# A change to a kernel

A Trainium2 kernel in Tile. Each change is traced through the code before it is run; then its result is given, and at the end why.

## The inputs

From the reference program:

~~~python
D_MODEL = 1024
BATCH = 1
SEQ = 1024
DEPTH = 1
GRID_W = 64
D_MIX = D_MODEL
EPS = 1e-6
CONV_W = 256
CONV_K = 3
NA_HEADS = 4
NA_DH = 64
NA_W = NA_HEADS * NA_DH
NA_KH = 8
NA_KW = 16
GDN_HEADS = 4
GDN_DK = 128
GDN_DV = 128
GDN_W = GDN_HEADS * GDN_DV
GDN_CONV_K = 3
GDN_CHUNK = 64
GDN_QKV = 2 * GDN_HEADS * GDN_DK + GDN_W
IN_SPLITS = (CONV_W, CONV_W, CONV_W, NA_W, NA_W, NA_W, GDN_QKV, GDN_W, 2 * GDN_HEADS, 2 * GDN_HEADS)
D_IN = 3 * CONV_W + 3 * NA_W + GDN_QKV + GDN_W + 4 * GDN_HEADS
N_GROUPS = 4
EXPERTS_PER_GROUP = 8
N_EXPERTS = N_GROUPS * EXPERTS_PER_GROUP
TOP_K = 2
D_EXPERT = 512
MOE_BLOCK = 256
kernel_name = "hybrid_parallel_conv_na_gdn_hmoe_encoder"
~~~

The reference program's inputs, by name, type and shape:

~~~text
x: float32 [1, 1024, 1024]
c: float32 [1, 1024]
norm_mix_w: float32 [1, 1024]
norm_ffn_w: float32 [1, 1024]
w_ada: float32 [1, 1024, 6144]
b_ada: float32 [1, 6144]
w_in: float32 [1, 1024, 3600]
conv_a_w: float32 [1, 3, 256]
na_rpb: float32 [1, 4, 15, 31]
gdn_conv_w: float32 [1, 3, 1536]
gdn_a_log: float32 [1, 2, 4]
gdn_dt_bias: float32 [1, 2, 4]
gdn_norm_w: float32 [1, 128]
w_out: float32 [1, 1024, 1024]
router_group_w: float32 [1, 1024, 4]
router_group_b: float32 [1, 4]
router_expert_w: float32 [1, 1024, 32]
router_expert_b: float32 [1, 32]
expert_w1: float32 [1, 32, 1024, 512]
expert_w3: float32 [1, 32, 1024, 512]
expert_w2: float32 [1, 32, 512, 1024]
final_norm_w: float32 [1024]
~~~

## The kernel

This version passes the check below. Parts that the changes do not touch are left out, as marked.

~~~python
from contextlib import ExitStack
import numpy as np
import concourse.bass as bass
import concourse.tile as tile
from concourse import mybir
F32 = mybir.dt.float32
F32R = mybir.dt.float32r
I32 = mybir.dt.int32
AF = mybir.ActivationFunctionType
OP = mybir.AluOpType
AX = mybir.AxisListType
PSUM = bass.MemoryType.PSUM
P = 128
T = 1024
# ... lines 15 to 30 left out
def _body(ctx, tc, nc, I, O):
    pe, act, dve, pool, sp = nc.tensor, nc.scalar, nc.vector, nc.gpsimd, nc.sync
# ... lines 33 to 43 left out
    M = {n: ident if not i else masks[:, i - 1] if i < 4 else emasks[:, i - 4] for i, n in enumerate(MASKS)}
# ... lines 45 to 47 left out
    def split(hi, lo, src):
        return act.copy(hi, src), dve.tensor_sub(lo, src, hi.bitcast(F32))
    half = const.tile([P, 8], F32, name="half")
    dve.memset(half, -0.5)
    dram = ctx.enter_context(tc.tile_pool(name="dram", bufs=1, space=bass.MemoryType.DRAM))
    def rsqrt_col(dst, src, scale, eps):
        n = src.shape[-1]
        t = small.tile([P, n], F32, name=f"rs{n}", tag=f"rs{n}")
        dve.tensor_scalar(t, src, scale, eps, op0=OP.mult, op1=OP.add)
# ... lines 57 to 75 left out
    qkv_d = dram.tile([12, P, T], F32, name="qkv_d")
# ... lines 77 to 98 left out
    def rounds(*threads, until=None):
        live = list(threads)
        left = list(threads if until is None else until)
        while left:
            for g in list(live):
                if next(g, live) is live:
# ... lines 105 to 111 left out
    def fast(g, n):
        for i, _ in enumerate(g):
# ... lines 114 to 128 left out
    def wload(kind, i, q=sp):
        src = win[kind][i]
        _, nk, n = src.shape
        w = wview(F32, "wr", nk, n)
        q.dma_start(w.rearrange("p k n -> p (k n)"), src.rearrange("p k n -> p (k n)"))
# ... lines 134 to 170 left out
    def x_turn(t, xn, xnT):
        for h in range(2):
# ... lines 173 to 175 left out
            act.copy(xnT[:, 4 * h:4 * h + 4, t % 4 * P:(t % 4 + 1) * P], pt)
# ... lines 177 to 193 left out
    for i in range(2):
        acc = st.tile([P, D], F32, name=f"acc{i}")
        for k in range(KT):
# ... lines 197 to 201 left out
            if i == 0 and k == 2:
                sp.dma_start(iota, I["iota"].to_broadcast([P, P]))
# ... lines 204 to 248 left out
    def tick():
        for g in list(behind):
            if next(g, behind) is behind:
# ... lines 252 to 301 left out
    def tok_first(ws, evac):
        n_ = ws[0][0].shape[-1]
        for ts in ((0, 1, 2), (3,), (4, 5, 6), (7,)):
            pss = [psm.tile([P, 512], F32, name="mm") for t in ts]
            for k in range(KT):
                wh, wl = ws[k // 4]
                for t, ps in zip(ts, pss):
                    for i, (a, b) in enumerate(((hl, wh), (hh, wl), (hh, wh))):
# ... lines 310 to 313 left out
    def zero_fill():
# ... lines 315 to 317 left out
        for c in range(NT):
            sp.dma_start(t_d[c].rearrange("a (p i f) -> (a p) i f", i=8, f=129), zt[:, None, :].to_broadcast([P, 8, 129]))
            yield
    def late_rows():
# ... lines 322 to 332 left out
        for n, (i, h, k, dst, nm) in enumerate(todo):
            c = slice(h * 512, (h + 1) * 512)
# ... lines 335 to 362 left out
    def gates():
        yield from _gates(nc, tc, I, lt, psl, M, ga_sb, par, asc, ones, g_d, ga_d, gb_d, cols, totc)
        for a in range(2):
            p = slice(64 * a, 64 * a + 64)
# ... lines 367 to 369 left out
    def evac_v(t, ps):
        act.copy(v_sb[:, t], ps[:, :256])
        dve.tensor_copy(ga_sb[:, t], ps[:, 256:272])
    def evac_q(hp, h, ps):
        c = slice(h * 512, (h + 1) * 512)
        for j in range(2):
            src = ps[64 * j:64 * j + 64]
            q = qs[2 * hp + j]
            act.activation(q[0:64, c], src, AF.Copy, scale=0.125)
            dve.scalar_tensor_tensor(q[64:128, c], src, 0.125, q[0:64, c].bitcast(F32),
                                     op0=OP.mult, op1=OP.subtract)
    def evac_k(hp, h, ps):
        c = slice(h * 512, (h + 1) * 512)
        for j in range(2):
            src = ps[64 * j:64 * j + 64]
            ka, kb = k1[2 * hp + j], k2[2 * hp + j]
            act.copy(ka[0:64, c], src)
            act.copy(ka[64:128, c], src)
            dve.tensor_sub(kb[0:64, c], src, ka[0:64, c].bitcast(F32))
            dve.tensor_sub(kb[64:128, c], src, ka[0:64, c].bitcast(F32))
    held = {}
# ... lines 391 to 399 left out
    def evac_gq(i, h, ps):
        x = padded(i) if h == 0 else held["x"]
        act.copy(x[:, 1 + h * 512:1 + (h + 1) * 512], ps)
        if h == 1:
# ... lines 404 to 408 left out
            sp.dma_start(qkv_d[i], t1)
    def evac_cc(m, h, ps):
        if h == 0:
            held["cc"] = gx.tile([P, T], F32, name="t1")
        act.copy(held["cc"][:, h * 512:(h + 1) * 512], ps)
# ... lines 414 to 418 left out
    def evac_cb(m, h, ps):
        c = slice(h * 512, (h + 1) * 512)
# ... lines 421 to 453 left out
    def na_scores(hp, b, j, bias, nb, psn):
        inner = 2 <= b <= 5
        nk = 576 if inner else 512
        kn = nk // 2
# ... lines 458 to 460 left out
        for g in range(2):
            kc = slice(rs * 64 + g * kn, rs * 64 + (g + 1) * kn)
            pe.matmul(s[:, g, :kn], qs[h][:, b * P:(b + 1) * P], k1[h][:, kc], start=True, stop=False)
            pe.matmul(s[:, g, :kn], qs[h][:, b * P:(b + 1) * P], k2[h][:, kc], start=False, stop=True)
        pv = nb.tile([P, 576], F32, name="pr")[:, :nk]
        nm = small.tile([P, 1], F32, name="nm")
        dve.tensor_tensor_reduce(out=pv.rearrange("p (a b) -> p a b", a=2), in0=s[:, :, :kn],
# ... lines 468 to 476 left out
    def na_thread(hp, nb, psn):
# ... lines 478 to 481 left out
        for it in todo + [None]:
# ... lines 483 to 487 left out
                cur = it, na_scores(hp, b, j, bias[j], nb, psn)
            yield
            if prev:
                (hp, b, j), (pv, nk, rs) = prev
                nch = (nk + P - 1) // P
                if j == 0:
                    po = psn.tile([P, 2, P], F32, name="po")
                pT = nb.tile([P, 5, P], F32, name="pT")
                pt = psn.tile([P, 4, P], F32, name="pt")
                for c in range(4):
                    pe.transpose(pt[:, c], pv[:, c * P:(c + 1) * P], ident)
                act.copy(pT[:, 0:4], pt)
                if nch == 5:
                    pe.transpose(po[:64, 1], pv[:, 512:576], ident)
                    act.copy(pT[:64, 4], po[:64, 1])
                yield
                for c in range(nch):
                    w = min(P, nk - c * P)
                    pe.matmul(po[64 * j:64 * j + 64, 0], v_sb[:w, rs // 2 + c, (2 * hp + j) * 64:(2 * hp + j + 1) * 64],
                              pT[:w, c], start=c == 0, stop=c == nch - 1)
                if j == 1:
                    yo = nb.tile([P, P], F32, name="yo")
                    act.copy(yo, po[:, 0])
                    sp.dma_start(yc_d[2 + hp, :, b * P:(b + 1) * P], yo)
            prev = cur
            yield
        na_done.append(hp)
    na_ready = []
    def begin(hp):
        def f(ws):
            while len(na_done) < hp:
                yield
            operands()
        return [], f
    def ready(hp):
        def f(ws):
            na_ready.append(hp)
            yield
        return [], f
    def p1():
        gq = [proj_feat(1536 + P * i, evac_gq, i) for i in range(12)]
        return proj(*(g for hp in range(2) for g in (begin(hp), *qk[hp], ready(hp), *gq[6 * hp:6 * hp + 6])))
    nb = nctx.enter_context(tc.tile_pool(name="nb", bufs=2, side="right"))
    psn = nctx.enter_context(tc.tile_pool(name="psn", bufs=1, space=PSUM, side="right"))
    behind += [gates(), zero_fill(), late_rows()]
    rounds(chain(p1(), every=2), chain(na_thread(0, nb, psn), na_thread(1, nb, psn)))
    while behind:
        tick()
    lctx.close()
    nctx.close()
    actx = ctx.enter_context(ExitStack())
    qctx = ctx.enter_context(ExitStack())
    g1p = qctx.enter_context(tc.tile_pool(name="g1p", bufs=1, side="right"))
    gq = qctx.enter_context(tc.tile_pool(name="gq", bufs=2, side="right"))
    psg = qctx.enter_context(tc.tile_pool(name="psg", bufs=2, space=PSUM, side="right"))
    gc = actx.enter_context(tc.tile_pool(name="gc", bufs=2))
    psc = actx.enter_context(tc.tile_pool(name="psc", bufs=3, space=PSUM))
    H4 = [P, 4, P]
    colv = cols.rearrange("p q (d h c) -> p q d h c", d=2, h=4)
    c2v = cc2.rearrange("p (u c) a -> p u c a", c=NT)
    gav, gbv = (x.rearrange("(u s) j -> u (s j)", s=16) for x in (ga_d, gb_d))
    def m4(n):
        return M[n][:, None, :].to_broadcast(H4)
    def b4(ap):
        return ap[:, :, None].to_broadcast(H4)
    def tr4(src, ps):
        p_ = ps.tile(H4, F32, name="g")
        for h in range(4):
            pe.transpose(p_[:, h], src[:, h], ident)
        return p_
    def mm4(lhsT, rhs, ps):
        p_ = ps.tile(H4, F32, name="g")
        for h in range(4):
            pe.matmul(p_[:, h], lhsT[:, h], rhs[:, h], start=True, stop=True)
        return p_
    def dense(ap):
        return bass.AP(tensor=ap.tensor, offset=ap.offset, ap=[[P, P], [HS, 4], [1, P]])
    def blocks(ap):
        return bass.AP(tensor=ap.tensor, offset=ap.offset, ap=[[16 * P + 16, 32], [P, 16], [1, 16]])
    def flat(t):
# ... lines 568 to 589 stand in the diff
        for h in range(4):
            act.activation(sq, pk[:, h], AF.Square, accum_out=ssk[:, h:h + 1])
        rk = small.tile([P, 4], F32, name="rk")
        rsqrt_col(rk, ssk, 1.0, EPS)
        kn = gq.tile(H4, F32, name="kn")
        dve.tensor_mul(kn, pk, b4(rk))
        sp.dma_start(w_d[c, 3], flat(kn))
        yield
        pq = tr4(f[:, 0:4], psg)
        for h in range(4):
            act.activation(sq, pq[:, h], AF.Square, accum_out=ssq[:, c, h:h + 1])
        yield
        vt = gq.tile(H4, F32, name="vt", bufs=1)
# ... lines 603 to 612 stand in the diff
        yield True
        X, L = R[:, 4:8], R[:, 0:4]
        dve.copy_predicated(L, ui4, X)
        dve.tensor_mul(L, mm4(kT, kT, psg), L)
        for h in range(4):
            dve.tensor_scalar_mul(X[:, h], L[:, h], colv[:, 1, 1, h, c:c + 1])
            dve.tensor_scalar_mul(L[:, h], L[:, h], colv[:, 1, 0, h, c:c + 1])
        dve.copy_predicated(L, ui4, X)
        sp.dma_start(dense(l_d[c, 0]), L)
        yield
        LT = R[:, 4:8]
        act.copy(LT, tr4(L, psg))
# ... lines 625 to 639 stand in the diff
        N = g1p.tile([P, 2, 16, 16], F32, name="N")
        for i, c in enumerate(cs):
            for a in range(2):
                sp.dma_start(N[32 * i:32 * i + 32, a], blocks(l_d[c, a]))
        W = g1p.tile([P, 2, 16, 16], F32, name="W")
        pool.memset(W, 0.0)
        Wf = W.rearrange("p a i j -> p a (i j)")
        pool.memset(Wf[:, :, 0:256:17], 1.0)
        pr = g1p.tile([P, 2, 15, 15], F32, name="prod")
        for i in range(1, 16):
            dve.tensor_tensor(pr[:, :, :i, :i], N[:, :, i, None, :i].to_broadcast([P, 2, i, i]),
                              W[:, :, :i, :i].rearrange("p a j c -> p a c j"), op=OP.mult)
            dve.tensor_reduce(W[:, :, i, :i], pr[:, :, :i, :i], axis=AX.X, op=OP.add)
            if i % 2:
                yield
        pool.memset(Wf[:, 1, 0:256:17], 0.0)
        Z = g1p.tile([P, 2, 16, 16], F32, name="Z")
        pool.tensor_add(Z[:, 0], W[:, 0], W[:, 1].rearrange("p i j -> p j i"))
        pool.tensor_add(Z[:, 1], W[:, 1], W[:, 0].rearrange("p i j -> p j i"))
        for i, c in enumerate(cs):
            for a in range(2):
                sp.dma_start(blocks(t_d[c, a]), Z[32 * i:32 * i + 32, a])
        done_b.update(cs)
        yield
    def prep_c(c):
        while c not in done_b:
            yield
        LT = gc.tile(H4, F32, name="LT")
        sp.dma_start(LT, dense(l_d[c, 1]))
        TT = gc.tile([P, 2, 4, P], F32, name="TT")
        for a in range(2):
            sp.dma_start(TT[:, a], dense(t_d[c, a]))
        yield
        for s in (16, 32, 64):
            BT = gc.tile(H4, F32, name="BT")
            D1 = gc.tile(H4, F32, name="D1")
            D2 = gc.tile(H4, F32, name="D2")
            pool.tensor_mul(BT, LT, m4(f"b{s}"))
            dve.tensor_mul(D1, TT[:, 0], m4(f"m{s}"))
            pool.tensor_mul(D2, TT[:, 1], m4(f"m{s}"))
            yield
            Y = gc.tile(H4, F32, name="Y")
            act.copy(Y, mm4(BT, D1, psc))
            yield
            if s < 64:
                dve.tensor_add(TT[:, 0], mm4(D2, Y, psc), TT[:, 0])
            dve.tensor_add(TT[:, 1], mm4(Y, D2, psc), TT[:, 1])
            yield
        for d, n in ((0, "ui"), (1, "li"))[::1 if c < 4 else -1]:
            to = gc.tile(H4, F32, name="to")
            for h in range(4):
                dve.scalar_tensor_tensor(to[:, h], TT[:, 1, h], colv[:, 2, d, h, c:c + 1], M[n], op0=OP.mult, op1=OP.mult)
            sp.dma_start(w_d[c, d], flat(to))
# ... lines 693 to 706 stand in the diff
    C = P
    mo = ctx.enter_context(tc.tile_pool(name="mo", bufs=1, side="right"))
    run = mo.tile([P, E], F32, name="run")
    dve.memset(run, 0.0)
    tab = mo.tile([P, 2, E], F32, name="tab")
    dve.memset(tab, 0.0)
    pos = mo.tile([P, 2, NT], F32, name="pos")
    eid = mo.tile([P, NT, 2], F32, name="eid")
    slot = mo.tile([P, NT, 2, 2], F32, name="slot")
    ix = mo.tile([P, E], I32, name="ix")
    nov = mo.tile([P, E], F32, name="nov")
    oend = mo.tile([P, E], F32, name="oend")
    novi = mo.tile([1, 1], I32, name="novi")
    bt = mo.tile([P, 1], F32, name="bt")
    oacc = mo.tile([P, NT, 4, P], F32, name="oacc")
    rows4 = oacc.rearrange("p (i t) h q -> p i (t h q)", i=4)
    g2row = rows4[:, 3]
    vctx = ctx.enter_context(ExitStack())
    vp = vctx.enter_context(tc.tile_pool(name="vp", bufs=1, side="right"))
    psr = vctx.enter_context(tc.tile_pool(name="psr", bufs=2, space=PSUM, side="right"))
    S = [None, None]
    at = [-1, -1]
    def visits(d):
        for s in range(NT):
            c = s if d == 0 else 7 - s
            while c not in done_c:
                yield
            u = lambda h: (d * 4 + h) * NT + c
            wd = []
            for i, n in ((4, "v"), (d, "t"), (3, "k"), (2, "m")):
                w = vp.tile(H4, F32, name=f"w{n}{d}")
                sp.dma_start(flat(w), w_d[c, i])
                wd.append(w)
            wv, wt, wk, wm = wd
            pool.tensor_mul(wm, wm, m4("li" if d else "ui"))
            if s:
                kT = vp.tile(H4, F32, name=f"k{d}")
                sp.dma_start(flat(kT), kn_d[c])
                qT = vp.tile(H4, F32, name=f"q{d}")
                sp.dma_start(qT, qkv_d[0:4, :, c * P:(c + 1) * P].rearrange("i p t -> p i t"))
                pk = mm4(kT, S[d], psr)
                for h in range(4):
                    dve.scalar_tensor_tensor(wv[:, h], pk[:, h], cols[:, 5, u(h):u(h) + 1], wv[:, h],
                                             op0=OP.mult, op1=OP.add)
                yield
                pq = mm4(qT, S[d], psr)
                o = oacc[:, c]
                for h in range(4):
                    qc = cols[:, 3, u(h):u(h) + 1]
                    if s < 4:
                        act.activation(o[:, h], pq[:, h], AF.Copy, scale=qc)
                    else:
                        dve.scalar_tensor_tensor(o[:, h], pq[:, h], qc, o[:, h], op0=OP.mult, op1=OP.add)
                yield
            vn = vp.tile(H4, F32, name=f"vn{d}")
            pv = mm4(wt, wv, psr)
            act.copy(vn, pv)
            if s < NT - 1:
                vd = vp.tile(H4, F32, name=f"vd{d}")
                dve.tensor_mul(vd, pv, b4(colv[:, 4, d, :, c]))
                yield
                pd = mm4(wk, vd, psr)
                if s == 0:
                    S[d] = vp.tile(H4, F32, name=f"S{d}")
                    act.copy(S[d], pd)
                else:
                    for h in range(4):
                        dve.scalar_tensor_tensor(S[d][:, h], S[d][:, h], totc[:, u(h):u(h) + 1], pd[:, h],
                                                 op0=OP.mult, op1=OP.add)
                yield
            pa = mm4(wm, vn, psr)
            if s == 0:
                act.copy(oacc[:, c], pa)
            else:
                dve.tensor_add(oacc[:, c], pa, oacc[:, c])
            at[d] = s
            yield
    vis = [visits(0), visits(1)]
    g1row = wp.tile([P, D], F32, name="g1row", bufs=1)
    sp.dma_start(g1row, g1_d.to_broadcast([P, D]))
# ... lines 787 to 806 left out
    dump("qkv", qkv_d)
# ... lines 808 to 821 left out
    sp.dma_start(gnw, I["gdn_nw"].to_broadcast([P, P]))
# ... lines 823 to 827 left out
    def row_loads():
        act.dma_start(a2row, a2_d.to_broadcast([P, D]))
        act.dma_start(b2row, b2_d.to_broadcast([P, D]))
        act.dma_start(rw, I["router_w"].rearrange("(k p) n -> p k n", p=P))
        act.dma_start(rb, I["router_b"].to_broadcast([P, 36]))
    def mixed(xt, k0, yh, yl, h):
        cs = slice(h * 512, (h + 1) * 512)
# ... lines 835 to 841 left out
        dve.tensor_add(xt[:, cs], po, xt[:, cs])
# ... lines 843 to 849 left out
    def route(c, i, lg, wq):
        def r(name, n=1, own=True):
            return wq.tile([P, n], F32, name=f"{name}{i}") if own else wqs.tile([P, n], F32, name=name)
        def first(w, src, mx, rev):
            m = r("m")
            dve.scalar_tensor_tensor(w, src, mx, rev, op0=OP.is_equal, op1=OP.mult)
# ... lines 856 to 866 left out
        dve.scalar_tensor_tensor(em.rearrange(g8, g=4), gw_[:, :, None].to_broadcast([P, 4, 8]), -1e30,
# ... lines 868 to 913 left out
    def first_half():
        for i, c in enumerate(order):
            tk = slice(c * P, (c + 1) * P)
            yc = fp.tile(H4, F32, name="fc", bufs=FB)
            sp.dma_start(yc, yc_d[:, :, tk].rearrange("k p t -> p k t"))
            xt = x2[c] = rc.tile([P, D], F32, name="x2", bufs=5)
            sp.dma_start(xt, I["x"][tk])
            yh, yl = (fp.tile(H4, F32R, name=n, bufs=FB) for n in ("fh", "fl"))
            cp = act.copy(yh, yc)
# ... lines 923 to 945 left out
    def second_half(c, i, wq):
        tk = slice(c * P, (c + 1) * P)
        z = wq.tile(H4, F32, name=f"z{i}")
        sp.dma_start(flat(z), z_d[c])
        pool.tensor_mul(z, z, gnw[:, None, :].to_broadcast(H4))
        while c not in started or min(at) < max(c, 7 - c):
            yield
        sq = wq.tile([P, P], F32, name=f"h{i}")
# ... lines 954 to 967 left out
        yh, yl = (wq.tile(H4, F32R, name=f"{n}{i}") for n in ("yh", "yl"))
# ... lines 969 to 972 left out
        for h in range(2):
            cs = slice(h * 512, (h + 1) * 512)
# ... lines 975 to 977 left out
            sp.dma_start(x2_d[tk, cs], xt[:, cs])
            act.activation(flat(z), xt[:, cs], AF.Square, accum_out=ss[:, h:h + 1])
# ... lines 980 to 982 left out
    def norm_route(c, i, wq):
        tk = slice(c * P, (c + 1) * P)
# ... lines 985 to 989 left out
        for h in range(2):
            cs = slice(h * 512, (h + 1) * 512)
            dve.scalar_tensor_tensor(xn[:, cs], xt[:, cs], rs, a2row[:, cs], op0=OP.mult, op1=OP.mult)
            (dve if c in order[-2:] else pool).tensor_add(xn[:, cs], xn[:, cs], b2row[:, cs])
        sp.dma_start(xn_d[tk], xn)
# ... lines 995 to 997 left out
        for g in range(2):
            pt = (psh or psw).tile(H4, F32, name="ht", bufs=2 if psh else 1)
            for j in range(4):
                pe.transpose(pt[:, j], xn[:, (4 * g + j) * P:(4 * g + j + 1) * P], ident)
            hT.append(wq.tile(H4, F32, name=f"hT{g}{i}"))
            act.copy(hT[g], pt)
            yield
        pl = psw.tile(H4, F32, name="ht")
# ... lines 1006 to 1011 left out
        if "x2" in O:
            sp.dma_start(O["lg"][:, c], lg)
            sp.dma_start(O["x2"][tk], xt)
            sp.dma_start(O["hf"][tk], xn)
# ... lines 1016 to 1029 left out
    def load_tile(src, q=sp):
        w = big_tile()
        flying.append(q.dma_start(w.rearrange("p k n -> p (k n)"), src).ins)
# ... lines 1033 to 1035 left out
    def load(src, q=sp):
        loaded.append(load_tile(src, q))
# ... lines 1038 to 1062 left out
    def prefetch():
# ... lines 1064 to 1075 left out
        sp.dma_start(g2row, g2_d.to_broadcast([P, D]))
    def together(*gs):
        live = list(gs)
        while live:
            for g in list(live):
                if next(g, live) is live:
# ... lines 1082 to 1119 left out
    def by_size():
# ... lines 1121 to 1131 left out
        act.copy(tabT, tt)
# ... lines 1133 to 1144 left out
        pe.matmul(ps[:, :E], ie.to_broadcast([E, P]), pm, start=True, stop=True)
# ... lines 1146 to 1159 left out
        pe.matmul(ps[:, :E], kc.to_broadcast([E, P]), ident[:E, :E], start=True, stop=True)
# ... lines 1161 to 1186 left out
    class Block:
# ... lines 1188 to 1211 left out
        def gated(self, n):
            if self.both:
                self.hc = ex.tile([P, KT, P], F32, name="xl").rearrange("p (i k) f -> p i k f", i=2)
                for i in range(2):
                    act.copy(self.hc[:, i].rearrange("p k f -> p (k f)"), self.hs[i])
# ... lines 1217 to 1242 left out
        def y(self, w, g):
            if g == 0 and self.yo is None:
# ... lines 1245 to 1261 left out
    def out_on_chip(b, weights, yo, hot, x2t):
        ys = []
        for g in range(2):
            b.y(weights(), g)
            yh, yl = (ex.tile([P, 512], F32R, name=n, tag="xh xl".split()[i]) for i, n in enumerate(("yh", "yl")))
# ... lines 1267 to 1276 left out
    def slots_of(ebs, ob):
# ... lines 1278 to 1282 left out
        for i, eb in enumerate(ebs):
            dve.tensor_scalar(on, eid, eb, None, op0=OP.is_equal)
            dve.tensor_mul(sl[:, :, :, i], slot, on[:, :, :, None].to_broadcast([P, NT, 2, 2]))
# ... lines 1286 to 1318 left out
    for p in range(E):
        places_.append([])
        for i, o in enumerate(range(0, room_of(p), C)):
# ... lines 1322 to 1332 left out
    def hidden(bs, weights, between=iter(())):
# ... lines 1334 to 1343 left out
        for n, b in enumerate(bs):
# ... lines 1345 to 1370 left out
    for p, bs in enumerate(places_):
# ... lines 1372 to 1376 left out
        if p == E - 2:
# ... lines 1378 to 1380 left out
            for i, b in enumerate(pair):
                b.yo = pyo[64 * i:64 * i + b.n]
        if p == E - 1:
            x2t = [big_tile() for _ in range(4)]
            fnw = big_tile().rearrange("p k n -> p (k n)")[:, :D]
            sp.dma_start(fnw, I["final_w"].to_broadcast([P, D]))
            hots = big_tile(F32R)
            for i, b in enumerate(pair):
# ... lines 1389 to 1398 left out
        for n, b in enumerate(bs):
            b.t(n)
    for i, xt in enumerate(x2t):
# ... lines 1402 to 1426 left out
    with tc.For_i(0, nv):
        sp.dma_start(g2row, g2_d.to_broadcast([P, D]))
# ... lines 1429 to 1444 left out
def _gates(nc, tc, I, gp, ps, M, ga_sb, par, asc, ones, g_d, ga_d, gb_d, cols, totc):
    pe, act, dve, pool, sp = nc.tensor, nc.scalar, nc.vector, nc.gpsimd, nc.sync
# ... lines 1447 to 1450 left out
    for t0 in range(0, NT, 4):
# ... lines 1452 to 1454 left out
        act.copy(gT[:, t0 * P:(t0 + 4) * P].rearrange("p (a b) -> p a b", a=4), pt)
# ... lines 1456 to 1517 left out
    cs = gp.tile([P, 4, 16], F32, name="cs")
    gv = g.rearrange("p (b j) -> p b j", j=16)
    f, r = slice(0, 64), slice(64, 128)
    dve.tensor_copy(cs[f, :, 0:1], gv[f, :, 0:1])
    dve.tensor_copy(cs[r, :, 15:16], gv[r, :, 15:16])
    for j in range(1, 16):
        if j % 5 == 0:
            yield
        dve.tensor_add(cs[f, :, j:j + 1], cs[f, :, j - 1:j], gv[f, :, j:j + 1])
        i = 15 - j
        dve.tensor_add(cs[r, :, i:i + 1], cs[r, :, i + 1:i + 2], gv[r, :, i:i + 1])
    yield
    off = gp.tile([P, 4], F32, name="off")
    dve.tensor_copy(off[f, 1:2], cs[f, 0, 15:16])
    dve.tensor_copy(off[r, 2:3], cs[r, 3, 0:1])
    for j in (1, 2):
        dve.tensor_add(off[f, j + 1:j + 2], off[f, j:j + 1], cs[f, j, 15:16])
        dve.tensor_add(off[r, 2 - j:3 - j], off[r, 3 - j:4 - j], cs[r, 3 - j, 0:1])
    Gv = G.rearrange("p (b j) -> p b j", j=16)
    dve.tensor_copy(Gv[f, 0], cs[f, 0])
    dve.tensor_copy(Gv[r, 3], cs[r, 3])
    for j in range(1, 4):
        dve.tensor_scalar(Gv[f, j], cs[f, j], off[f, j:j + 1], None, op0=OP.add)
        dve.tensor_scalar(Gv[r, 3 - j], cs[r, 3 - j], off[r, 3 - j:4 - j], None, op0=OP.add)
# ... lines 1542 to 1582 left out
    pe.matmul(tb, tot.to_broadcast([P, P]), M["ident"].rearrange("p (u a) -> p u a", a=2)[:, :, 0],
# ... lines 1584 to 1602 left out
def prep(i):
# ... lines 1604 to 1630 left out
    for i, n in enumerate(("expert_w1", "expert_w3")):
# ... lines 1632 to 1662 left out
    I = {k: nc.dram_tensor(k, v.shape, mybir.dt.from_np(v.dtype), kind="ExternalInput").ap()
         for k, v in arrays.items()}
# ... lines 1665 to 1669 left out
~~~

## The check

Each version is built for the chip and then run in the instruction-level simulator with its race detector on. The run must end, and the outputs must be finite and agree with the reference within bounds. A version can fail by a data race, a semaphore race, a deadlock, NaN or inf, wrong values, a read of memory that it has not written, or a refusal by the build. The simulator fills memory that was never written with NaN and refuses most reads of bytes that still belong to an earlier tile. Tile gives a tile its slot at its first write; tiles of one tag take their slots in the order in which the code first writes them, while other ready work may be reordered; a deadlock over slots is found when the kernel is built.

## Change 1, to the kernel above

~~~diff
--- before.py
+++ after.py
@@ -568,22 +568,20 @@
         return t.rearrange("p h t -> p (h t)")
     ui4 = M["ui"].bitcast(I32)[:, None, :].to_broadcast(H4)
     done_a, done_b, done_c = set(), set(), set()
-    def prep_load(c, d):
-        tk = slice(c * P, (c + 1) * P)
+    def prep_rows(c, d):
         f = gq.tile([P, 12, P], F32, name=f"f{d}", bufs=1)
-        sp.dma_start(f, qkv_d[:, :, tk].rearrange("i p t -> p i t"))
-        R = gq.tile([P, 8, P], F32, name=f"R{d}")
+        sp.dma_start(f, qkv_d[:, :, c * P:(c + 1) * P].rearrange("i p t -> p i t"))
+        return f
+    def prep_gates(c, d):
+        R = gq.tile([P, 8, P], F32, name=f"R{d}", bufs=1)
         for a, src in ((0, gav), (1, gbv)):
-            sp.dma_start(R[64 * a:64 * a + 64], src[:, tk][None].to_broadcast([64, 8, P]))
-        return f, R
+            sp.dma_start(R[64 * a:64 * a + 64], src[:, c * P:(c + 1) * P][None].to_broadcast([64, 8, P]))
+        return R
     def prep_a(c, f, R):
         Rv = R.rearrange("p u (a j) -> p u a j", a=2)
         dve.tensor_tensor(Rv, Rv, c2v[:, :, c, :, None].to_broadcast([P, 8, 2, 64]), op=OP.subtract)
         act.activation(R, R, AF.Abs)
         act.activation(R, R, AF.Exp, scale=-1.0)
-        m = gq.tile(H4, F32, name="m")
-        act.copy(m, R[:, 4:8])
-        dve.copy_predicated(m, ui4, R[:, 0:4])
         sq = gq.tile([P, P], F32, name="sq", bufs=1)
         pk = tr4(f[:, 4:8], psg)
         ssk = small.tile([P, 4], F32, name="ssk")
@@ -603,10 +601,13 @@
         act.copy(vt, tr4(f[:, 8:12], psg))
         sp.dma_start(w_d[c, 4], flat(vt))
         yield
-        kT = gq.tile(H4, F32, name="kT")
+        kT = gq.tile(H4, F32, name="kT", bufs=3)
         act.copy(kT, tr4(kn, psg))
         sp.dma_start(kn_d[c], flat(kT))
         yield
+        m = gq.tile(H4, F32, name="m", bufs=1)
+        act.copy(m, R[:, 4:8])
+        dve.copy_predicated(m, ui4, R[:, 0:4])
         pkq = mm4(kT, f[:, 0:4], psg)
         dve.tensor_mul(m, pkq, m)
         sp.dma_start(w_d[c, 2], flat(m))
@@ -625,15 +626,16 @@
         sp.dma_start(dense(l_d[c, 1]), LT)
         done_a.add(c)
         yield
-    def prep_as(cs):
-        d = cs[0] // 7
-        nxt = prep_load(cs[0], d)
+    def prep_as(d, cs):
+        f, R = prep_rows(cs[0], d), prep_gates(cs[0], d)
         for i, c in enumerate(cs):
-            f, R = nxt
+            nxt = None
             for n in prep_a(c, f, R):
                 if n and i + 1 < len(cs):
-                    nxt = prep_load(cs[i + 1], d)
+                    nxt = prep_rows(cs[i + 1], d)
                 yield
+            if nxt is not None:
+                f, R = nxt, prep_gates(cs[i + 1], d)
     def prep_b(cs):
         while not done_a.issuperset(cs):
             yield
@@ -693,14 +695,13 @@
         done_c.add(c)
         yield
     halves = (0, 7, 1, 6, 2, 5, 3, 4)
-    lo, up = (0, 1, 2, 3), (7, 6, 5, 4)
     conv = [g for m in range(2) for g in (proj_feat(256 + P * m, evac_cc, m), proj_feat(512 + P * m, evac_cx, m),
                                           proj_feat(P * m, evac_cb, m))]
     zs = [proj_tok(g, evac_z(g)) for g in range(2)]
     inverses = chain(prep_b((0, 7, 1, 6)), prep_b((2, 5, 3, 4)))
     prj = proj(*conv, *zs, q=act)
     pcs = [chain(*(prep_c(c) for c in halves[i::2])) for i in range(2)]
-    pas = [prep_as(lo), prep_as(up)]
+    pas = [prep_as(d, cs) for d, cs in enumerate(((0, 6, 3), (7, 2, 4), (1, 5)))]
     rounds(*pas, prj, *pcs, inverses, until=[*pas, inverses])
     qctx.close()
     E = 32
~~~

### Trace

1. The diff, in order.
 - Hunk 1a: `prep_load` becomes `prep_rows` (tag `f{d}`, bufs=1) and `prep_gates` (tag `R{d}`, bufs=1, the pool default of 2 before).
 - Hunk 1b: the tile `m` (pool `gq`), with its copy and `copy_predicated`, leaves the head of `prep_a`.
 - Hunk 2: `kT` goes from 2 to 3 slots. `m` reappears after the `kT` yield with bufs=1.
 - Hunk 3: `prep_as(d, cs)` loads rows at `yield True` and gates after the inner loop ends.
 - Hunk 4: two prep threads of four chunks become three: (0,6,3), (7,2,4), (1,5), with d = 0, 1, 2. They share the tags `sq`, `kn`, `vt`, `kT`, `m` in `gq` and `g` in `psg`.

2. Space. Per partition `f` is 12*128*4 = 6144 bytes, `R` is 4096, and `m` and `kT` are 2048 each. Before: 2*6144 + 4*4096 + 2*2048 + 2*2048 = 36864. After: 3*6144 + 3*4096 + 2048 + 3*2048 = 38912. The growth is 2048 bytes. Other pools stand in omitted lines, so no total can be formed. `psg` stays at two slots of H4 = 2048 bytes, one PSUM bank each.

3. Does the moved `m` read values already overwritten? It reads `R[:, 4:8]` and `R[:, 0:4]` after the Exp. The first later write to R is `dve.copy_predicated(L, ui4, X)`, which follows `yield True` and comes after `m` in the code. The intervening steps touch only `f`, `kn`, `kT`, `vt`. `m` therefore gets the same values. Operand kinds are unchanged: ScalarE copy, then VectorE predicate, both in SBUF.

4. Can `f{d}` with one slot block itself? The next `prep_rows` runs at `yield True`; the last read of the old `f` is `mm4(kT, f[:, 0:4], psg)` just before it. The old tile has all its readers in the code by then. For `R{d}`, `prep_gates` runs only after `prep_a` is exhausted, so `LT` and `L` have had their last use. For the last chunk `nxt` stays None and the loop ends. Both closed by that order.

5. Chunk coverage: {0,6,3} + {7,2,4} + {1,5} is all eight. `prep_b((0, 7, 1, 6))` waits on `done_a`; 0, 7, 1 are first chunks and 6 a second one. `d` only names tags here; the Python waits are all satisfiable.

6. Now the shared tags under three threads. `rounds` steps each live thread in turn (`for g in list(live): if next(g, live) is live`). The first trip of each thread runs from the loads to the first `yield`, which comes after `sp.dma_start(w_d[c, 3], flat(kn))`. Call the threads A (chunk 0), B (7), C (1). Round 1 writes, per thread: `pk = tr4(f[:, 4:8], psg)`, the squares into `sq`, then `kn` from `pk`. Round 2 writes `pq = tr4(f[:, 0:4], psg)` and again `act.activation(sq, pq[:, h], ...)`.
 The first-write order of tag `g` in `psg` is thus A.pk, B.pk, C.pk, A.pq, B.pq, C.pq. No other printed user takes tiles from `psg`: `prep_c` uses `psc`, and `prep_b` uses no PSUM.

7. Lifetime of `sq`: `sq = gq.tile([P, P], F32, name="sq", bufs=1)`. The same tile is written in round 1 and again, after the yield, in round 2. A.sq is therefore not released until A's squares of A.pq are done. B.sq cannot get its slot before that, nor C.sq before B's turn.

8. Does the old pair of threads close this? There the order was A.pk, B.pk, A.pq. A.pk takes slot 0, B.pk slot 1. A squares, makes `kn`, and releases slot 0. A.pq takes slot 0, A's second squares run, `sq` is freed, and B proceeds. One PSUM slot per waiting thread was enough.

9. With three threads, by hand:
 - A.pk slot 0, B.pk slot 1. A has `sq`; A's squares, `rsqrt_col`, and `dve.tensor_mul(kn, pk, b4(rk))` finish, so slot 0 is free.
 - Next in tag order is C.pk, whose transposes need only `f2`. It takes slot 0.
 - A.pq must follow C.pk in tag `g` and needs a slot: slot 1 holds B.pk, slot 0 holds C.pk.
 - B.pk is freed only after B's squares and B's `kn` product. B's squares write B.sq, which needs A.sq released.
 - A.sq is released only after A's squares of A.pq, and A.pq has no slot.
 - C.pk is freed only after C.sq, which comes after B.sq.
 The cycle is A.pq → slot of B.pk or C.pk → B.sq → A.sq → A.pq.

10. Can reordering break the cycle? Placing A.pq before C.pk would, but that is a change of first-write order inside tag `g`, which Tile keeps. Work of other tags, such as `prj` or `prep_c`, frees neither `sq` nor a `psg` slot. Raising `kT` to three slots and using one slot for `R` and `m` touches neither tag. The cycle stands.

11. The other shared tags, briefly. `kn` has two slots for three threads: C.kn waits for A's `tr4(kn, psg)`, leaving C.pk in one bank while the other could cycle, so by itself it need not lock. `vt` and `m` are each released after their store, in the same trip. `kT` has a slot for each thread.

12. Weighing. Values, addresses and operand rules look intact in the printed lines. The slot cycle occurs in the very first two rounds, does not depend on timing, and precedes any simulation, since slots are assigned when the kernel is built. The forecast is a deadlock between the single `sq` slot and the two `psg` slots.

Verdict before the run: it deadlocks (chance of passing: 4 in 100).

### Result

The version deadlocked.

~~~text
DeadlockException: Deadlock detected!
Tile W_4131 (needed by I-4132, InstMemset from kernel.py::647) is waiting for a slot of tag 'W' (without tag= or offset=, a tile's tag is its name) of pool 'g1p' (bufs=1); all of that tag's slots are held by W_3833.
Tile m_3401 (needed by I-3402, InstTensorCopy from kernel.py::609) is waiting for a slot of tag 'm' (without tag= or offset=, a tile's tag is its name) of pool 'gq' (bufs=1); all of that tag's slots are held by m_3389.
Tile sq_3233 (needed by I-3240, InstActivation from kernel.py::589) is waiting for a slot of tag 'sq' (without tag= or offset=, a tile's tag is its name) of pool 'gq' (bufs=1); all of that tag's slots are held by sq_3207.
Tile g_3294 (needed by I-3295, InstMatmult from kernel.py::556) is waiting for a slot of tag 'g' (without tag= or offset=, a tile's tag is its name) of pool 'psg' (bufs=2); all of that tag's slots are held by g_3234, g_3260.
Tile f0_3399 (needed by I-3400, InstDMACopy from kernel.py::573) is waiting for a slot of tag 'f0' (without tag= or offset=, a tile's tag is its name) of pool 'gq' (bufs=1); all of that tag's slots are held by f0_3199.
Tile f1_3411 (needed by I-3412, InstDMACopy from kernel.py::573) is waiting for a slot of tag 'f1' (without tag= or offset=, a tile's tag is its name) of pool 'gq' (bufs=1); all of that tag's slots are held by f1_3225.
Tile f2_3423 (needed by I-3424, InstDMACopy from kernel.py::573) is waiting for a slot of tag 'f2' (without tag= or offset=, a tile's tag is its name) of pool 'gq' (bufs=1); all of that tag's slots are held by f2_3251.
Tile R0_3516 (needed by I-3517, InstDMACopy from kernel.py::578) is waiting for a slot of tag 'R0' (without tag= or offset=, a tile's tag is its name) of pool 'gq' (bufs=1); all of that tag's slots are held by R0_3201.
[cut]
~~~

## Trying a fix

Step 9 found this cycle: sq_3207 is A.sq, sq_3233 B.sq (line 589); g_3234 and g_3260 are B.pk and C.pk, and g_3294 is A.pq (line 556). The message is cut. A separate `sq` per round releases A.sq before A.pq, without more space.

~~~diff
--- before.py
+++ after.py
@@ -595,4 +595,5 @@
         yield
         pq = tr4(f[:, 0:4], psg)
+        sq = gq.tile([P, P], F32, name="sq", bufs=1)
         for h in range(4):
             act.activation(sq, pq[:, h], AF.Square, accum_out=ssq[:, c, h:h + 1])
~~~

The first squares of A, B and C now pass one `sq` slot along without needing any `pq`. C.pk may still wait for the third `kn`, but the other `psg` slot carries A.pq through C.v and then A's `tr4(kn, psg)`, which frees A.kn. One `m` slot drains in thread order. The patch adds no bytes; the change's own 2048 extra bytes remain the main risk, since other pools are not all printed. Chance of passing: 77 in 100.

The patched version passed the check.

The run confirms that the cycle is gone and that no second deadlock, race or shortage of space hid behind it; the patched version was not run on a chip. The patch cures the fault and keeps all of the change. A's second squares now wait for C's first squares in the single `sq` slot. `kn` still has two slots for three threads, which leaves C.pk waiting without locking.

## Why change 1 failed

A tile keeps its slot until its last use, and tiles of one tag are first written in code order; the rule comes from the stated slot order and the code. With two threads, the first `pk` freed a slot and no third `pk` took it, so the first thread's `pq` fitted and its `sq` could be released.

On a chip. The build stops while the instructions are being ordered, so no program exists and nothing reaches a chip.

The trace in hindsight. The forecast was right, and step 9 decided it. Step 3's list of what the intervening steps touch leaves out `sq`, `ssk`, `ssq`, `rk` and the PSUM tiles, none of which is `R`. The byte sums of step 2 recount to 36864 and 38912. Step 6 takes the turn order from `rounds`, whose body is partly left out; the printed tile ids fit that order. Step 11's finding that two `kn` slots for three threads "by itself need not lock" is borne out: the patched version keeps both and passes. Step 11 and the patch do not weigh the shared tags `ssk`, `rk` and `rs4` of the pool `small`, whose slots are set in left-out lines; that they do not lock rests on the passing run.

To carry over. When a change adds an interleaved thread to shared tags, list the first-write order of each tag over the rounds, and check that a tile that holds the last slot of its tag across a `yield` does not need, for its release, a further slot of a tag that the waiting threads have filled.
